# A change to a kernel

A Trainium2 kernel in raw Bass. Each change is traced through the code before it is run; then its result is given, and at the end why.

## The inputs

From the reference program:

~~~python
D_MODEL = 1024
BATCH = 1
SEQ = 2048
DEPTH = 1
DEC_BATCH = 8
DEC_SEQ = 8
PAST_LEN = 16384
PAGE_SIZE = 128
N_MEM = 256
MIX_WIDTH = 2 * D_MODEL
ML_WIDTH = D_MODEL
ML_HEADS = 4
ML_HEAD_DIM = ML_WIDTH // ML_HEADS
CONV_CH = D_MODEL // 2
CONV_K = 3
XA_WIDTH = D_MODEL // 2
XA_HEADS = 4
XA_HEAD_DIM = XA_WIDTH // XA_HEADS
CHUNK = 64
EPS = 1e-6
IN_SIZES = [ML_WIDTH] * 5 + [ML_HEADS, ML_HEADS] + [CONV_CH] * 4 + [XA_WIDTH] * 2
IN_COLS = sum(IN_SIZES)
kernel_name = "hybrid_mlstm_shortconv_memxattn_step"
_drawn_inputs = setup_inputs
def setup_inputs(seed: int = 0) -> dict:
    key = jax.random.key(seed)
    ks = jax.random.split(key, 20)
    nrm = jax.random.normal
    f32 = jnp.float32
    x_prompt = nrm(ks[0], (BATCH, SEQ, D_MODEL), f32)
    x_sample = nrm(ks[1], (DEC_BATCH, DEC_SEQ, D_MODEL), f32)
    state_mlstm_C = 0.05 * nrm(ks[2], (DEPTH, DEC_BATCH, ML_HEADS, ML_HEAD_DIM, ML_HEAD_DIM), f32)
    state_mlstm_n = 0.5 * nrm(ks[3], (DEPTH, DEC_BATCH, ML_HEADS, ML_HEAD_DIM), f32)
    state_mlstm_m = jax.random.uniform(ks[4], (DEPTH, DEC_BATCH, ML_HEADS), f32, 0.0, 4.0)
    state_conv = 0.5 * nrm(ks[5], (DEPTH, DEC_BATCH, CONV_K - 1, CONV_CH), f32)
    cache_mem_k = nrm(ks[6], (DEPTH, DEC_BATCH, N_MEM, XA_HEADS, XA_HEAD_DIM), f32)
    cache_mem_v = nrm(ks[7], (DEPTH, DEC_BATCH, N_MEM, XA_HEADS, XA_HEAD_DIM), f32)
    mem_prompt = nrm(ks[8], (BATCH, N_MEM, D_MODEL), f32)
    g_norm = 1.0 + 0.05 * nrm(ks[9], (DEPTH, D_MODEL), f32)
    w_in = nrm(ks[10], (DEPTH, D_MODEL, IN_COLS), f32) * D_MODEL ** -0.5
    forget_bias = jnp.tile(jnp.linspace(3.0, 6.0, ML_HEADS, dtype=f32), (DEPTH, 1))
    b_if = jnp.concatenate([0.1 * nrm(ks[11], (DEPTH, ML_HEADS), f32),
                            forget_bias + 0.1 * nrm(ks[12], (DEPTH, ML_HEADS), f32)], axis=-1)
    g_head = 1.0 + 0.05 * nrm(ks[13], (DEPTH, ML_WIDTH), f32)
    conv_w = nrm(ks[14], (DEPTH, CONV_K, CONV_CH), f32) * CONV_K ** -0.5
    conv_b = 0.02 * nrm(ks[15], (DEPTH, CONV_CH), f32)
    g_mem = 1.0 + 0.05 * nrm(ks[16], (DEPTH, D_MODEL), f32)
    w_mem_kv = nrm(ks[17], (DEPTH, D_MODEL, 2 * XA_WIDTH), f32) * D_MODEL ** -0.5
    w_out = nrm(ks[18], (DEPTH, MIX_WIDTH, D_MODEL), f32) * MIX_WIDTH ** -0.5
    g_final = 1.0 + 0.05 * nrm(ks[19], (D_MODEL,), f32)
    return {"x_prompt": x_prompt, "x_sample": x_sample,
            "state_mlstm_C": state_mlstm_C, "state_mlstm_n": state_mlstm_n,
            "state_mlstm_m": state_mlstm_m, "state_conv": state_conv,
            "cache_mem_k": cache_mem_k, "cache_mem_v": cache_mem_v,
            "mem_prompt": mem_prompt,
            "g_norm": g_norm, "w_in": w_in, "b_if": b_if, "g_head": g_head,
            "conv_w": conv_w, "conv_b": conv_b, "g_mem": g_mem, "w_mem_kv": w_mem_kv,
            "w_out": w_out, "g_final": g_final}
def setup_inputs(seed=0):
    import zlib
    import numpy as np
    out = dict(_drawn_inputs(seed))
    spreads = {}
    factors = {'g_head': 2.912, 'conv_b': 8.0, 'cache_mem_k': 3.737, 'cache_mem_v': 2.917}
    for name, (base, spread) in spreads.items():
        noise = np.random.default_rng([zlib.crc32(name.encode()), seed]).standard_normal(out[name].shape)
        drawn = base * np.exp(spread * noise) if base else spread * noise
        out[name] = __import__('jax').numpy.asarray(drawn.astype(out[name].dtype))
    for name, factor in factors.items():
        out[name] = (out[name] * factor).astype(out[name].dtype)
    return out
~~~

## The kernel

This version passes the check below. Parts that the changes do not touch are left out, as marked.

~~~python
from contextlib import ExitStack
import concourse.bass as bass
from concourse import mybir
F32 = mybir.dt.float32
F32R = mybir.dt.float32r
ALU = mybir.AluOpType
ACT = mybir.ActivationFunctionType
AX = mybir.AxisListType
P = 128
D = 1024
KD = D // P
T = 2048
DB, DT = 8, 8
# ... lines 14 to 41 left out
def layer(nc, x_prompt, x_sample, st_C, st_n, st_m, st_conv, mem_k, mem_v, mem_prompt,
          g_norm, w_in, b_if, g_head, conv_w, conv_b, g_mem, w_mem_kv, w_out, g_final,
# ... lines 44 to 46 left out
    with ctx:
        S, X, M = (Semaphores(nc, stage) for stage in ("proj", "attend", "recur"))
        ctx.enter_context(nc.allow_non_contiguous_dma(reason="small states and gates change their layout"))
        def dram(name, shape):
            return nc.dram_tensor(name, shape, F32, kind="Internal").ap()
        def sb(c, name, shape, dt=F32, side="left"):
            return c.enter_context(nc.sbuf_tensor(name, shape, dt, side=side))
# ... lines 54 to 61 left out
        bank = [ctx.enter_context(nc.psum_tensor(f"bank{i}", [P, 512], F32)) for i in range(8)]
        ident = sb(ctx, "ident", [P, P])
        columns = gate_columns(lambda *a: sb(ctx, *a))
        def overlay(at, name, shape, dt=F32):
            with ExitStack() as c:
                if at:
                    sb(c, "to_" + name, [P, at // 4])
                return sb(c, name, shape, dt)
        last_y = overlay(0, "last_y", [P, 2, KM, P], F32R)
        raw = sb(ctx, "raw", [P, KD, 512])
# ... lines 72 to 76 left out
        yh, yl = (overlay(137216 + 4 * D * i, name, [P, KM, P], F32R) for i, name in enumerate(("out_yh", "out_yl")))
        block = ctx.enter_context(nc.Block())
        with ExitStack() as c01:
# ... lines 80 to 82 left out
            with ExitStack() as c:
                sb(c, "xl_front", [P, 28 * HALF - (SLOTS + 2) * D])
                rows = sb(c, "rows", [P, SLOTS, D])
                gm, junk = sb(c, "gm", [P, D]), sb(c, "junk", [P, D])
            xl = sb(c01, "xl", [P, 7, 4, HALF], F32R)
            with ExitStack() as c:
                project(nc, block, S, X, lambda *a: sb(c, *a), bank, ident, w, xf, convw, wstage, xh, xl, rows, gm, junk, raw, work, yh, yl,
                        columns, x_prompt, x_sample, g_norm, mem_prompt, g_mem, w_mem_kv, mk_prompt, mv_prompt, w_in, w_out, b_if,
# ... lines 91 to 97 left out
        late_w = tuple(overlay(4 * 4 * D * i, name, [P, 4, D], F32R) for i, name in enumerate(("x_wx_h", "x_wx_l")))
        res = overlay(46080, "x_res", [P, 2, D])
        attend(nc, block, S, X, overlay, bank, w, ident, raw, work, convw, area, nT, mask, smask, kv, late_w, res, yh, yl, wmh, wml,
               work[:, 2104:2112], mem_k, mem_v, mv_prompt, w_out, x_prompt, x_sample, st_n)
        recur(nc, block, X, M, overlay, bank, w, ident, raw, last_y, work, wide, syhl, area, nT, mask, smask, columns, late_w, res, yh, yl,
# ... lines 103 to 112 left out
def row_bcast(v, n):
    return v.partition_broadcast(n)
# ... lines 115 to 124 left out
    at = a - PASS * s
# ... lines 126 to 134 left out
NR = 8
SLOTS = 7
# ... lines 137 to 147 left out
def raw_pairs(raw):
    return raw.ap().rearrange("p k n -> p (k n)").rearrange("p (r k n) -> p r k n", r=2, k=KD)
def pair_weights(w_in, kind, i):
    rows = w_in[0].rearrange("(k p) n -> p k n", p=P)
    if kind in ("u", "cv"):
        first, second = {"u": (1, 2), "cv": (0, 3)}[kind]
        return [(slice(P * j, P * (j + 1)), rows[:, :, COL_CV + a * CC + P * i:COL_CV + a * CC + P * (i + 1)])
                for j, a in enumerate((first, second))]
    at = FIRST_COLUMN[kind] + 2 * P * i
    return [(slice(0, 2 * P), rows[:, :, at:at + 2 * P])]
# ... lines 158 to 186 left out
                self.posted.append(tuple(posts))
                continue
            loads[p] += 16 * len(pair_weights_count(kind))
            self.loaded.append(loads[p])
            self.stored.append([list(x) for x in stores][p])
            for n in stored_rows(kind):
                stores[p][n] += 16 * store_parts(s, kind, i)
            self.posted.append(tuple(posts))
            if kind in ("z", "zx"):
                posts[0] += 2
            elif kind in ("u", "cv"):
                posts[0] += 1
            pairs += 1
        self.stores = stores
        self.posts = posts[0]
def pair_weights_count(kind):
    return (0, 1) if kind in ("u", "cv") else (0,)
def store_parts(s, kind, i):
    if kind == "qk":
        return 1 if i < 4 else 5
    return (4 + (s == PASSES - 1)) if kind in ("v", "o") else 1
def stored_rows(kind):
    return {"u": (), "cv": (0,), "gate": ()}.get(kind, (0, 1))
COUNTS = Counts()
def project(nc, block, S, X, sb, bank, ident, w, xf, convw, wstage, xh, xl, rows, gmem, junk, raw, work, yh, yl, columns, x_prompt, x_sample,
# ... lines 212 to 218 stand in the diff
    snap = sb("snap", [P, 4, HALF])
    stage = sb("stage", [P, 2, 2, PASS])
    xin = sb("xin2", [P, D])
    gx = sb("gx2", [P, D])
    wkv = (*(stage[:, 0].rearrange("p a n -> p (a n)")[:, 0:D], stage[:, 1].rearrange("p a n -> p (a n)")[:, 0:D]),
           snap.ap().rearrange("p a n -> p (a n)")[:, 0:D])
    memT = work[:, 0:KD * NM].rearrange("p (k s) -> p k s", k=KD)
    kvs = work[:, 0:2048].rearrange("p (i n) -> p i n", i=4)
    mkT = xin[:, :].rearrange("p (h s) -> p h s", h=H)
    ss1, sd1, rs1 = (sb(n, [P, NR]) for n in ("ss1", "sd1", "rs1"))
    eps = sb("eps", [P, 1])
    ss = sb("ss2", [P, 6, 2])
    ms = sb("ms2", [P, 6])
    rs = sb("rs2", [P, 6])
    mhalf = sb("mhalf", [P, 1])
    gall = sb("gall", [P, 15, 8])
    graw, gd = gall[:, 0:KD], gall[:, KD:12]
    gate_weights = gall.ap().rearrange("p k n -> p (k n)")
    small = sb("small", [P, 88])
    cw = small[:, 8:20].rearrange("p (a j) -> p a j", a=3)
    cb = small[:, 20:24]
    cst = small[:, 24:88].rearrange("p (b w j) -> p b w j", b=DB, w=2)
    keep = sb("keep", [P, 4, 2])
    cnew = sb("cnew", [P, 1 + DB, 2, 4])
    us = sb("us", [P, DB, 10])
    bif = sb("bif", [P, 1])
    R96 = H * NT + H * DB
    gi, gf, gF, gt, gz, gw = (sb(n, [R96, P]) for n in ("gi", "gf", "gF", "gt", "gz", "gw"))
    gi2, gf2 = gF, gw
    gm = sb("gm1", [R96, 1])
    fl, gl, mn, mprev = (sb(n, [H, NT]) for n in ("fl", "gl", "mn", "mprev"))
    ut = work[:, 0:PASS + 2]
    yc = work[:, PASS + 2:2 * PASS + 2]
# ... lines 252 to 257 stand in the diff
    G = 2 * UNITS_A_PASS + 1
    CN = COUNTS
    LAST_U = JOBS.index((PASSES - 1, "u", 3))
    mkT0, q0, yc0 = (work[:, a:b].rearrange("p (h t) -> p h t", h=4) for a, b in WORK_PARTS)
    pr0 = wstage[:, :].rearrange("p (h t) -> p h t", h=H)
    mx0, nb0, sums0, rsum0 = (work[:, 2048 + H * i:2048 + H * (i + 1)] for i in range(4))
    def row_count(u):
        return P if u < 2 else ROW_TILES[0][u - 2][1]
    def moved(u):
        return sum(1 if x < 2 else len(pieces(0, x - 2)) for x in range(u + 1))
    def backs(u, kh):
        src = bank[2 * (u % 2) + kh].ap().rearrange("p (k n) -> p k n", k=4)
        if u < 2:
            return [(memT[:, 4 * kh:4 * kh + 4, u * P:(u + 1) * P], src)]
        return [(xf[:, HOME[half, kh], :, to:to + n], src[:, :, at:at + n]) for half, to, n, at in pieces(0, u - 2)]
    def place(q):
        return q % UNITS_A_PASS
    def source(q, b):
        r = wraw[:, CN.pair[q] % 2]
        return (r[:, 0:4, 0:P], wt[:, 0], wt[:, 1], r[:, 4:8, 0:P], r[:, 0:4, P:2 * P], r[:, 4:8, P:2 * P], wt[:, 2])[b]
    def next_block(q, i):
        return {0: (2, i - 4), 1: (2, i + 3)}.get(q, (q + 1, i))
    def halves(q, b):
        return wh[:, b], wl[:, b], wl[:, b]
    def made(q, b):
        return 4 * CN.pair[q] + {1: 1, 2: 2, 4: 3, 6: 4}.get(b, 0)
# ... lines 284 to 288 left out
        s, at = q // UNITS_A_PASS, place(q) - after
# ... lines 290 to 293 left out
        to, at = {"qk": (w["qk"], 2 * i), "z": (w["z"], 2 * i),
                  "qx": (w["xa"], 2 * i), "zx": (w["xa"], 4 + 2 * i), "cv": (w["yc"], i)}[kind]
# ... lines 296 to 300 left out
        to = w["vob"][("v", "o", "qk").index(kind), PASS // SQ * s:PASS // SQ * s + groups]
        for b in range(4):
            sp.dma_start(to[:, :, 4 * f + b, :].rearrange("g i j -> i g j"),
                         made[SQ * b:SQ * (b + 1), 0:SQ * groups].rearrange("p (g j) -> p g j", j=SQ)).then_inc(sem, 16)
        if s == PASSES - 1 and kind != "qk":
            sp.dma_start(w["vo"][8 * (kind == "o") + f], made[:, SQ * groups:PASS]).then_inc(sem, 16)
    def outputs(q):
        p = CN.pair[q] % 2
        return [[stage[:, p, n, HALF * half:HALF * (half + 1)] for half in range(2)] for n in range(2)]
    def before_write(eng, q, n):
        r = CN.pair[q]
        p = r % 2
        wait(eng, S[f"stored{p}{n}"], CN.stored[q][n])
        wait(eng, S["post"], CN.posted[q - 1][0] if q else 0)
    def turned_before(s, i):
        return sum(len(pieces(x + 1, j)) for x in range(s + 1) for j in range(6) if (x, j) < (s, i))
    @block.sync
    def _(sp):
        def load_rows(u):
            wait(sp, S["x_turned"], u - SLOTS + 1)
            wait(sp, S["rows_squared"], u - SLOTS + 1)
            src = mem_prompt[0, u * P:(u + 1) * P, :] if u < 2 else x_rows(x_prompt, x_sample, 0, u - 2)
            sp.dma_start(rows[:row_count(u), u % SLOTS, :], src).then_inc(S[f"rows_loaded{u % SLOTS}"], 16)
        def load_kv(k):
            wait(sp, S["wkv_used"], k - 2)
            sp.dma_start(wkv[k % 3], w_mem_kv[0, k * P:(k + 1) * P, :]).then_inc(S[f"wkv_loaded{k % 3}"], 16)
# ... lines 327 to 341 stand in the diff
        sp.dma_start(graw[:, :, :], w_in[0, :, COL_IF:COL_IF + 8].rearrange("(k p) n -> p k n", p=P)).then_inc(S["graw_loaded"], 16)
        sp.wait_ge(S["bif_zero"], 1)
        for half in range(2):
            sp.dma_start(bif[64 * half:64 * half + 8, :], b_if[0].rearrange("(a b) -> a b", b=1)).then_inc(S["bif_loaded"], 16)
        def load(q):
            if q >= N or JOBS[q][1] == "gate":
                return
            r = CN.pair[q]
            if r >= 2:
                old = [x for x in range(q) if JOBS[x][1] != "gate" and CN.pair[x] == r - 2][0]
                sp.wait_ge(S["w_low"], CN.block[old] + 7)
            for cols, src in pair_weights(w_in, *JOBS[q][1:]):
                sp.dma_start(wraw[:, r % 2, :, cols], src).then_inc(S[f"raw_loaded{r % 2}"], 16)
        def store(q):
            if q < 0:
                return
            if JOBS[q][1] == "gate":
                s = JOBS[q][0]
                sp.wait_ge(S["gate_evacuated"], s + 1)
                for j in range(4):
                    at = PASS * s + HALF * (j // 2)
                    sp.dma_start(w["gate"][8 * (j % 2):8 * (j % 2) + 8, at:at + HALF],
                                 gst[32 * j:32 * j + 8, :]).then_inc(S["gate_out"], 16)
                return
            kind, p = JOBS[q][1], CN.pair[q] % 2
            for n in stored_rows(kind)[::-1]:
# ... lines 368 to 397 left out
        def gate_chain(q):
# ... lines 399 to 436 left out
                        gate_stores[0] += 1
                if name == "a":
                    sp.dma_start(w["wc"].rearrange("(r a) -> r a", a=1), gf[:, P - 1:P]).then_inc(S["wc_stored"], 16)
            if at == 23:
                sp.wait_ge(S["wc_stored"], 16)
                sp.dma_start(columns["wcb"][:, :], row_bcast(w["wc"][0:H * NT], P)).then_inc(S["decay_loaded"], 16)
        def conv_states(q):
            if q == G + 21:
                sp.wait_ge(S["crow_ready"], 1)
                sp.dma_start(conv_prompt[0, 0].rearrange("w (j p) -> (w j) p", p=P), crow[0:8, :]).then_inc(S["conv_state_stored"], 16)
                sp.dma_start(conv_sample[0].rearrange("b w (j p) -> (b w j) p", p=P), crow[8:72, :]).then_inc(S["conv_state_stored"], 16)
        def conv_weight(q):
            k = (q - G - 1) // 6
            if q > G and (q - G) % 6 == 1 and k < 4:
                wait(sp, S["wc_low"], k)
                sp.dma_start(wstage[:, :], w_out[0, (KM + k) * P:(KM + k + 1) * P, :]).then_inc(S["wstage_loaded"], 16)
        def next_stage(q):
            if q == N - 2:
                sp.wait_ge(S["post"], CN.posts)
                sources = (w["mkT"], w["xa"][0:H, :, 0:P].rearrange("f p t -> p f t"), w["yc"][:, :, 0:P].rearrange("f p t -> p f t"))
                for (a, b), src in zip(WORK_PARTS, sources):
                    sp.dma_start(work[:, a:b].rearrange("p (h t) -> p h t", h=4), src).then_inc(X["first_inputs"], 16)
            if q >= N - 2:
                p = CN.pair[q] % 2
                sp.wait_ge(S["w_low"], CN.block[q] + 7)
                for k in (2 * p, 2 * p + 1):
                    sp.dma_start(late_weights(raw)[:, k, :], w_out[0, (12 + k) * P:(13 + k) * P, :]).then_inc(X[f"wx_loaded{p}"], 16)
        load(2)
        sp.dma_start(srow[0:8, :], g_head[0].rearrange("(f p) -> f p", p=P)).then_inc(S["small_loaded"], 16)
        sp.dma_start(srow[8:20, :], conv_w[0].rearrange("a (j p) -> (a j) p", p=P)).then_inc(S["small_loaded"], 16)
        sp.dma_start(srow[20:24, :], conv_b[0].rearrange("(j p) -> j p", p=P)).then_inc(S["small_loaded"], 16)
        sp.dma_start(srow[24:88, :], st_conv[0].rearrange("b w (j p) -> (b w j) p", p=P)).then_inc(S["small_loaded"], 16)
        for q in range(N):
            if q + 2 < N and q:
                load(q + 2)
            load_x(q)
            next_stage(q)
            store(q - 1)
            gate_chain(q)
            conv_states(q)
            conv_weight(q)
        def finish():
            store(N - 1)
            for p in range(2):
                for n in range(2):
                    sp.wait_ge(S[f"stored{p}{n}"], CN.stores[p][n] - (16 if p == CN.pair[N - 1] % 2 else 0))
            sp.wait_ge(S["conv_state_stored"], 2 * 16)
            sp.wait_ge(S["decay_loaded"], 16)
            sp.wait_ge(S["gate_stored"], 16 * gate_stores[0])
        finish()
    @block.gpsimd
    def _(pool):
        pool.memset(eps[:, :], EPS).then_inc(S["eps_ready"], 1)
        pool.memset(ident[:, :], 0.0).then_inc(S["ident_zero"], 1)
        pool.wait_ge(S["ident_zero"], 1)
        pool.affine_select(out=ident[:, :], in_=ident[:, :], compare_op=ALU.not_equal, fill=1.0, base=0,
# ... lines 493 to 558 left out
    def _(pe):
# ... lines 560 to 568 left out
        def gates(q):
# ... lines 570 to 574 left out
            for k in range(4):
                for j, (at, x) in enumerate(((0, A11), (4, A12), (0, S1), (KD, A22))):
# ... lines 577 to 579 left out
        def turn(q):
# ... lines 581 to 586 left out
            for k in range(KD):
                m = pe.transpose(bank[6 + k // 4][:, (k % 4) * P:(k % 4) * P + n], xin[:n, k * P:(k + 1) * P], ident[:n, :n])
            m.then_inc(S["x_turned2"], 1)
        def turn_columns(q):
            if q != G + 22:
                return
            pe.wait_ge(S["gate_ws_scaled"], 1)
            pe.wait_ge(S["gate_em"], 1)
            pe.wait_ge(S["gate_scanned"], 1)
            pe.wait_ge(S["gate_evacuated"], PASSES)
            for n, tile in enumerate((gi, gw, gt)):
                m = pe.transpose(bank[6][:, n * R96:(n + 1) * R96], tile[:, :], ident[:R96, :R96])
            for j in range(4):
                for n, tile in enumerate((gi, gw, gt)):
                    m = pe.matmul(bank[7][32 * j:32 * j + DT, 8 * n:8 * n + 8], tile[:, 0:DT],
                                  ident[:R96, H * NT:R96].rearrange("p (h i j) -> p j i h", h=H, i=2)[:, j], start=True,
                                  stop=True, skip_group_check=True)
            m.then_inc(S["columns_turned"], 1)
        def turn_small(q):
            if q != 2:
                return
            pe.wait_ge(S["small_loaded"], 64)
            pe.wait_ge(S["gate_evacuated"], 1)
            pe.transpose(bank[7][:, 0:88], srow, ident[:88, :88]).then_inc(S["small_turned"], 1)
        def turn_states(q):
            if q != G + 18:
                return
            pe.wait_ge(S["post"], CN.posted[LAST_U][0] + 1)
            pe.wait_ge(S["gate_evacuated"], PASSES)
            pe.transpose(bank[7][0:72, 0:P], cnew.ap().rearrange("p s w j -> p (s w j)"), ident[:, :]).then_inc(S["states_turned"], 1)
# ... lines 617 to 622 stand in the diff
                k, st = m // 2, m % 2
                pe.wait_ge(S[f"back{k // 4}"], st + 1)
                pe.wait_ge(S[f"wkv_loaded{k % 3}"], 16 * (k // 3 + 1))
                for kv in range(2):
                    last = pe.matmul(bank[4 + 2 * st + kv][:, :], memT[:, k, st * P:(st + 1) * P],
                                     wkv[k % 3][:, kv * 512:(kv + 1) * 512], start=(k == 0), stop=(k == KD - 1))
                if st:
                    last.then_inc(S["wkv_used"], 1)
            done[0] += steps
        for u in range(NR):
            n, p = row_count(u), u % 2
            if u < 2:
                pe.wait_ge(S[f"rows_loaded{u}"], 16)
            else:
                pe.wait_ge(S["rows_normed"], u - 1)
            if u >= 2:
                pe.wait_ge(S["back0"], moved(u - 2))
                pe.wait_ge(S["back1"], moved(u - 2))
            for k in range(KD):
                m = pe.transpose(bank[2 * p + k // 4][:, (k % 4) * P:(k % 4) * P + n],
# ... lines 643 to 650 stand in the diff
            pe.wait_ge(S["out_dve"], 3 * CN.pair[N - 1])
            for h in range(H):
                m = pe.matmul(bank[h // 2][:, (h % 2) * NM:(h % 2 + 1) * NM], q0[:, h, :], mkT0[:, h, :], start=True, stop=True)
                if h % 2:
                    m.then_inc(X["scores_summed"], 1)
        def turn_mem_keys():
            pe.wait_ge(S["kv_copied"], 4)
            for st in range(2):
                for h in range(H):
                    m = pe.transpose(bank[4 + st][:, h * P:(h + 1) * P], kvs[:, 2 * st, h * P:(h + 1) * P], ident[:, :])
                m.then_inc(S["key_turned"], 1)
        for q in range(N):
            if JOBS[q][1] == "gate":
                if q == 1:
                    turn_mem_keys()
                gates(q)
                continue
            if q == 2:
                pe.wait_ge(S["mkT_ready"], 2)
            r = CN.pair[q]
            b, g, h = (bank[3 * (r % 2) + x][:, 0:HALF] for x in range(3))
            wait(pe, S["snap"], 4 * (r - 1))
            product(q, 0, b, True)
            wait(pe, S["out_dve"], 3 * (r - 2) + 2 if r >= 2 else 0)
            product(q, 1, g, True)
# ... lines 676 to 691 left out
    def _(act):
        def w_high(q, b):
# ... lines 694 to 700 left out
            act.activation(halves(q, b)[0], source(q, b), ACT.Copy).then_inc(S["w_high"], 1)
        def x_high(q, b):
            if first_of_pass(q):
# ... lines 704 to 707 left out
                act.activation(xh[:, b], xf[:, b], ACT.Copy).then_inc(S["x_high"], 1)
        def evacuate(q, i):
# ... lines 710 to 713 left out
            if i in (0, 1, 2, 4):
# ... lines 715 to 720 left out
                act.activation(snap[:, n, :], g if n == 1 else b, ACT.Copy).then_inc(S["snap"], 1)
# ... lines 722 to 730 left out
        def tanh(q, n):
# ... lines 732 to 736 left out
            dst = thc[:, :] if kind == "cv" else th[n]
            act.activation(dst, stage[:, r % 2, n, :], ACT.Tanh, scale=0.5).then_inc(S["tanh_ready"], 1)
# ... lines 739 to 755 left out
        def gate_chain(q):
# ... lines 757 to 767 left out
            if at == 24:
                act.wait_ge(S["columns_turned"], 1)
                for n, name in enumerate(("gc", "wsc", "emc")):
                    act.activation(columns[name][:, :, :], bank[6][:, n * R96:n * R96 + H * NT].rearrange("p (h c) -> p h c", h=H),
                                   ACT.Copy).then_inc(S["columns_made"], 1)
                act.wait_ge(S["gate_set"], 7)
                for j in range(4):
                    rows = slice(32 * j, 32 * j + DT)
                    act.activation(columns["sg"][rows], bank[7][rows, 0:24].rearrange("p (n i h) -> p n i h", n=3, i=2),
                                   ACT.Copy).then_inc(S["columns_made"], 1)
        def small_back(q):
            if q == 3:
                act.wait_ge(S["small_turned"], 1)
                act.activation(small[:, :], bank[7][:, 0:88], ACT.Copy).then_inc(S["small_ready"], 1)
                act.activation(work[:, 2104:2112], bank[7][:, 0:8], ACT.Copy).then_inc(S["small_ready"], 1)
            if q == G + 19:
                act.wait_ge(S["states_turned"], 1)
                act.activation(crow, bank[7][0:72, 0:P], ACT.Copy).then_inc(S["crow_ready"], 1)
        def conv_weight(q):
            at = q - G - 4
            if at >= 0 and at % 6 == 0 and at // 6 < 4:
                k = at // 6
                act.wait_ge(S["wstage_loaded"], 16 * (k + 1))
                act.activation(wch[:, k, :], wstage[:, :], ACT.Copy).then_inc(S["wc_high"], 1)
# ... lines 792 to 795 left out
            s = q // UNITS_A_PASS
            n = ROW_TILES[s + 1][i][1]
            act.wait_ge(S["pool_set"], 2)
            act.wait_ge(S["x_loaded"], 16 * (6 * s + i + 1))
            wait(act, S["x_rstd"], 6 * s + i)
            done = turned_before(s, i)
            wait(act, S["x_back0"], done)
            wait(act, S["x_back1"], done)
            for half in range(2):
                act.activation(bank[6 + half][:n, :], xin[:n, 512 * half:512 * (half + 1)], ACT.Square,
                               accum_out=ss[:n, i, half:half + 1]).then_inc(S["x_squared"], 1)
        def back(q):
            i = turned_tile(q, BACKS)
            if i is None:
                return
            s = q // UNITS_A_PASS
            act.wait_ge(S["x_turned2"], 6 * s + i + 1)
            wait(act, S["x_high"], 7 * (s + 1) if s else 0)
            wait(act, S["x_low"], 7 * (s + 1))
            src = bank[6].ap().rearrange("p (k n) -> p k n", k=4)
            for half, to, n, at in pieces(s + 1, i):
                act.activation(xf[:, HOME[half, 0], :, to:to + n], src[:, :, at:at + n], ACT.Copy).then_inc(S["x_back0"], 1)
        def square_rows(u):
            n, c = row_count(u), slice(u, u + 1)
            act.wait_ge(S[f"rows_loaded{u % SLOTS}"], 16 * (u // SLOTS + 1))
            wait(act, S["rows_squared"], u)
# ... lines 822 to 831 stand in the diff
            else:
# ... lines 833 to 847 stand in the diff
        def memory_out(q, i):
            if q == 0 and i == 3:
                act.wait_ge(S["wkv_used"], KD)
                act.wait_ge(S["rstd_ready"], 2)
                for n in range(4):
                    act.activation(kvs[:, n, :], bank[4 + n][:, :], ACT.Copy, scale=rs1[:, n // 2:n // 2 + 1]).then_inc(S["kv_copied"], 1)
            if q == 0 and i in (3, 5):
                act.wait_ge(S["kv_copied"], 4)
                for n in (i - 3, i - 2):
                    st, kv = n // 2, n % 2
                    dst = (mk_prompt, mv_prompt)[kv][0, 0].rearrange("s h d -> s (h d)")[st * P:(st + 1) * P, :]
                    act.dma_start(dst, kvs[:, n, :]).then_inc(S["kv_stored"], 16)
            if q == 1 and i == 0:
                for st in range(2):
                    act.wait_ge(S["key_turned"], st + 1)
                    act.activation(mkT[:, :, st * P:(st + 1) * P], bank[4 + st].ap().rearrange("p (h s) -> p h s", h=H),
                                   ACT.Copy).then_inc(S["mkT_ready"], 1)
                act.wait_ge(S["mkT_ready"], 2)
                act.dma_start(w["mkT"], mkT).then_inc(S["mkT_stored"], 16)
        def next_stage(q, i):
            if q != N - 1:
                return
            if i == 1:
                act.wait_ge(X["first_inputs"], 48)
                act.activation(yh[:, 0:4, :], yc0, ACT.Copy).then_inc(X["cv_high"], 1)
            if i == 4:
# ... lines 874 to 878 left out
        for q in range(N):
            for i in range(7):
# ... lines 881 to 886 left out
                if i == 3:
                    small_back(q)
                    squares(q)
                    back(q)
# ... lines 891 to 898 left out
    def _(dve):
# ... lines 900 to 913 left out
        def evacuate(q, i):
# ... lines 915 to 919 left out
            out, src, add, n = {3: (c11, h, 0, 0), 5: (c12, g, 2, 1), 6: (c21, h, 3, 0)}[i]
# ... lines 921 to 923 left out
            dve.tensor_tensor(out, src, snap[:, add, :], ALU.add).then_inc(S["out_dve"], 1)
# ... lines 925 to 983 left out
        def gate_conv(q, part):
            p = CN.pair[q] % 2
            b, z = stage[:, p, 0, :], stage[:, p, 1, :]
            if part == 0:
                tanhs[0] += 1
                dve.wait_ge(S["tanh_ready"], tanhs[0])
                ch.step(dve.scalar_tensor_tensor(z, thc[:, :], 1.0, z, ALU.add, ALU.mult))
# ... lines 991 to 1055 left out
        def norm(q):
            i = turned_tile(q, NORMS)
            if i is None:
                return
            s = q // UNITS_A_PASS
            n = ROW_TILES[s + 1][i][1]
            if s == i == 0:
                dve.wait_ge(S["gain_loaded"], 16)
            dve.wait_ge(S["x_rstd"], 6 * s + i + 1)
            dve.scalar_tensor_tensor(xin[:n, :], xin[:n, :], rs[:n, i:i + 1], gx[:n, :], ALU.mult,
                                     ALU.mult).then_inc(S["x_normed"], 1)
        def back(q):
            i = turned_tile(q, BACKS)
            if i is None:
                return
            s = q // UNITS_A_PASS
            dve.wait_ge(S["x_turned2"], 6 * s + i + 1)
            dve.wait_ge(S["gates_summed"], s + 1)
            src = bank[7].ap().rearrange("p (k n) -> p k n", k=4)
            for half, to, n, at in pieces(s + 1, i):
                dve.tensor_copy(xf[:, HOME[half, 1], :, to:to + n], src[:, :, at:at + n]).then_inc(S["x_back1"], 1)
        for tile, value in ((gi, MASKED), (gf, 0.0), (gz, 0.0), (gi2, 0.0), (gf2, 0.0)):
            dve.memset(tile[:, :], value).then_inc(S["gate_set"], 1)
        dve.memset(columns["sg"][:, 0:2], 0.0).then_inc(S["gate_set"], 1)
        dve.memset(columns["sg"][:, 2:3], 1.0).then_inc(S["gate_set"], 1)
        def norm_rows(u):
            n, c = row_count(u), slice(u, u + 1)
            dve.wait_ge(S["std_ready"], u + 1)
            dve.reciprocal(rs1[:n, c], sd1[:n, c]).then_inc(S["rstd_ready"], 1)
# ... lines 1085 to 1105 stand in the diff
        def combine_rows(b):
            at = (S1, S2, S3, S4).index(b)
            if at:
                dve.wait_ge(S["s_ready"], at)
            else:
                dve.wait_ge(S["back0"], moved(NR - 1))
# ... lines 1112 to 1119 stand in the diff
                rows_back(u - 1)
        rows_back(NR - 1)
        combine_rows(S1)
        first_low(0)
        combine_rows(S2)
        combine_rows(S3)
        combine_rows(S4)
        w_low(0, 0)
        for b in range(1, 7):
            first_low(b)
            w_low(0, b)
        dve.wait_ge(S["graw_loaded"], 16)
        dve.wait_ge(S["gall_zero"], 1)
        dve.tensor_tensor(gd[:, :, :], graw[:, 4:8, :], graw[:, 0:4, :], ALU.subtract).then_inc(S["gd_ready"], 1)
        def next_stage(q, i):
            if q != N - 1:
                return
            if i == 2:
                dve.wait_ge(X["cv_high"], 1)
                dve.tensor_tensor(yl[:, 0:4, :], yc0, yh[:, 0:4, :].bitcast(F32), ALU.subtract).then_inc(X["cv_split"], 1)
            if i == 3:
                for n in range(2):
                    dve.wait_ge(X["scores_summed"], n + 1)
                    ch.step(dve.tensor_reduce(mx0[:, 2 * n:2 * n + 2], bank[n].ap().rearrange("p (h s) -> p h s", h=2),
                                              AX.X, ALU.max))
                ch.sync()
# ... lines 1146 to 1152 left out
        for q in range(N):
            for i in range(7):
# ... lines 1155 to 1160 left out
                if i == 3:
                    back(q)
# ... lines 1163 to 1184 left out
def load_rows(sp, w, name, tile, t, sem):
    sp.dma_start(tile, w[name][:, :, t * P:(t + 1) * P].rearrange("f p t -> p f t")).then_inc(sem, 16)
def attend(nc, block, before, S, overlay, bank, w, ident, raw, work, convw, area, nT, mask, smask, kv, late_w, res, yh, yl, wmh, wml, gh,
# ... lines 1188 to 1218 left out
    at = {job: n for n, job in enumerate(jobs)}
# ... lines 1220 to 1235 left out
    def _(sp):
# ... lines 1237 to 1248 left out
        def load_x(t):
            if t < TILES:
                wait(sp, S[f"acc_stored{t % 2}"], 16 * (t // 2))
                src = tile_rows(x_rows, t) if t < NT else x_smp
                sp.dma_start(res[0:width(t), t % 2, :], src).then_inc(S[f"x_loaded{t % 2}"], 16)
# ... lines 1254 to 1306 left out
    def _(pe):
# ... lines 1308 to 1330 left out
        def turn_p(n):
            pe.wait_ge(S["p_ready"], 4 * n + 4)
            wait(pe, S["pT_ready"], 2 * n)
            for g in range(4):
                for s in range(2):
                    m = pe.transpose(bank[TURN[g // 2]][:, (g % 2) * NM + s * P:(g % 2) * NM + (s + 1) * P],
                                     pr[:, g, s * P:(s + 1) * P], ident[:, :])
# ... lines 1338 to 1359 left out
        def turn_pv(i):
# ... lines 1361 to 1363 left out
            for j in range(4):
                m = pe.transpose(bank[SPARE][:, j * P:(j + 1) * P], pvs[:, j, :], ident[:, :])
            m.then_inc(S["s_pv_turned"], 1)
        def turn_n():
            pe.wait_ge(S["s_n_loaded"], 16)
            for d in range(2):
                m = pe.transpose(bank[SPARE][:, d * DB * H:(d + 1) * DB * H], nrow[:, d * P:(d + 1) * P],
                                 ident[:DB * H, :DB * H])
# ... lines 1372 to 1429 left out
    def _(act):
        def wx_high(k):
            act.wait_ge(S[f"wx_loaded{(k - 4) // 2}"], 32)
            act.activation(wxh[k], late_weights(raw)[:, k - 4, :], ACT.Copy).then_inc(S["wx_high"], 1)
        def conv_high(t):
            if t < TILES:
                wait(act, S[f"yc_loaded{t % 2}"], 16 * ((t + 1) // 2))
                wait(act, S["cv_used"], t)
                act.activation(yh[:, 0:4, 0:width(t)], yc[t % 2][:, :, 0:width(t)], ACT.Copy).then_inc(S["cv_high"], 1)
        def xa_high(t):
# ... lines 1440 to 1444 left out
            act.activation(yh[:, 4:8, 0:width(t)], xst[:, :, :] if t < NT else sy[:, :, :], ACT.Copy).then_inc(S["xa_high"], 1)
# ... lines 1446 to 1453 left out
        def p_back(n):
            wait(act, S["pv_summed"], sum(k == "t" for k, _ in jobs[:n]))
            wait(act, S["s_pv_summed"], sum(k == "s" for k, _ in jobs[:n]))
            for i in range(2):
                act.wait_ge(S["p_turned"], 2 * n + i + 1)
                act.activation(pT[:, 2 * i:2 * i + 2, :, :],
                               bank[TURN[i]].ap().rearrange("p (h s t) -> p h s t", h=2, s=2), ACT.Copy).then_inc(S["pT_ready"], 1)
# ... lines 1461 to 1469 left out
        def wm_high(k):
            if 0 <= k < KM:
# ... lines 1472 to 1474 left out
                act.activation(wmh[:, k, :], wst[k % 2], ACT.Copy, scale=gh[:, k:k + 1]).then_inc(S["wm_high"], 1)
# ... lines 1476 to 1486 left out
        for t in range(TILES):
# ... lines 1488 to 1496 left out
            for n in todo:
# ... lines 1498 to 1500 left out
                else:
# ... lines 1502 to 1504 left out
                    act.activation(pvs.rearrange("p j e -> p (j e)"), bank[PV][:, :], ACT.Copy).then_inc(S["s_pv_copied"], 1)
            if t == 0:
                load_keys(0)
                act.wait_ge(S["s_n_turned"], 1)
                act.activation(nT[:, :, :], bank[SPARE][:, 0:2 * DB * H].rearrange("p (d r) -> p d r", d=2),
                               ACT.Copy).then_inc(S["s_n_copied"], 1)
    @block.vector
    def _(dve):
# ... lines 1513 to 1533 left out
        def xa_low(t):
            dve.wait_ge(S["xa_high"], t + 1)
            src = xst[:, :, :] if t < NT else sy[:, :, :]
            dve.tensor_tensor(low(t, 4), src, yh[:, 4:8, 0:width(t)].bitcast(F32),
# ... lines 1538 to 1622 left out
def recur(nc, block, before, S, overlay, bank, w, ident, raw, last_y, work, wide, syhl, area, nT, mask, smask, columns, late_w, res, yh, yl,
# ... lines 1624 to 1714 left out
    def _(sp):
# ... lines 1716 to 1738 left out
        def gates(t):
            if 0 < t < NT:
                sp.wait_ge(S["y_split"], 2 * t)
                load_rows(sp, w, "z", z, t, S["z_loaded"])
# ... lines 1743 to 1761 left out
        load_rows(sp, w, "z", z, 0, S["z_loaded"])
# ... lines 1763 to 1781 left out
        sp.dma_start(gf[:, :], row_bcast(g_final, P)).then_inc(S["gf_loaded"], 16)
# ... lines 1783 to 1817 left out
    def _(pool):
        def ahead(t):
# ... lines 1820 to 1828 left out
            pool.tensor_tensor(nm[:, :, :], br[p][:, 0, :, :], mask[:, :].unsqueeze(1).broadcast_to([P, H, P]),
                               ALU.add).then_inc(S["nm_ready"], 1)
            for h in range(H if t else 0):
                wait(pool, S["num_summed"], 4 * (t - 1) + h + 1 if t >= 2 else 0)
                pool.tensor_tensor(qs[:, 2 * h:2 * h + 2, :], qk[:, p, 2 * h:2 * h + 2, :],
                                   br[p][:, 1, h, :].unsqueeze(1).broadcast_to([P, 2, P]),
                                   ALU.mult).then_inc(S["qs_ready"], 1)
        def ahead_unit(u):
# ... lines 1837 to 1841 left out
            pool.tensor_tensor(sqs[:, :, :], sq[:, p, :, :], sbr[:, p, 1, :].unsqueeze(1).broadcast_to([P, 2, SG]),
                               ALU.mult).then_inc(S["s_qs_ready"], 1)
        steps = [0]
        def power(ready, value, ss, ms, out, scale, done):
# ... lines 1846 to 1849 left out
            n = out.shape[1]
# ... lines 1851 to 1879 left out
    def _(pe):
        def turn_keys(t):
# ... lines 1882 to 1889 left out
            for i in range(8):
                m = pe.transpose(bank[1 + i // 4][:, (i % 4) * P:(i % 4 + 1) * P], qk[:, p, 8 + i, :], ident[:, :])
# ... lines 1892 to 1991 left out
        def unit_turn_vo(u):
# ... lines 1993 to 1995 left out
            for a in range(4):
                m = pe.transpose(bank[3][:, a * P:(a + 1) * P], svo[a], ident[:, :])
            m.then_inc(S["s_vo_turned"], 1)
        def turn_y(t):
# ... lines 2000 to 2003 left out
            for i in range(8):
                m = pe.transpose(bank[3 + i // 4][:, (i % 4) * P:(i % 4 + 1) * P],
                                 th[t % 2][:, i * P:(i + 1) * P], ident[:, :])
                if i % 4 == 3:
                    m.then_inc(S["y_turned"], 1)
        def turn_n():
            pe.wait_ge(S["C_updated"], updates_before(NT))
            pe.wait_ge(S["s_y_out"], 2 * UNITS)
            for d in range(2):
                m = pe.transpose(bank[SPARE][:DB * H, d * P:(d + 1) * P], nT[:, d, :], ident[:, :])
            m.then_inc(S["s_n_back"], 1)
        def unit_front(t, u):
# ... lines 2016 to 2019 left out
            for d in range(2):
                pe.transpose(bank[SPARE][:, d * P:(d + 1) * P], skp[:, p, d, :], ident[:, :])
# ... lines 2022 to 2041 left out
        def unit_turn_y(t, u):
            pe.wait_ge(S["s_y_ready"], u + 1)
            wait(pe, S["C_updated"], updates_before(t + 1))
            for d in range(2):
                m = pe.transpose(bank[SPARE][:, d * P:(d + 1) * P], so[:, u % 2, d * P:(d + 1) * P], ident[:, :])
# ... lines 2047 to 2100 left out
    def _(act):
# ... lines 2102 to 2107 left out
        def keys(t):
            if t >= NT:
                return
            if t >= SQUARES_FROM:
                act.wait_ge(S["keys_turned"], t - SQUARES_FROM + 1)
                for h in range(H):
                    act.activation(kw[t % 2][:, h, :], kw[t % 2][:, h, :], ACT.Copy, scale=wsc[:, h, t:t + 1]).then_inc(S["kw_ready"], 1)
# ... lines 2115 to 2117 left out
            for h in range(H):
                act.wait_ge(S["k_turned"], 2 * t + h // 2 + 1)
                act.activation(kw[t % 2][:, h, :], bank[1 + h // 2][:, (h % 2) * HD:(h % 2 + 1) * HD], ACT.Copy,
# ... lines 2121 to 2139 left out
        def unit_vo_back(u):
# ... lines 2141 to 2145 left out
            act.activation(sv[:, p, 0:HD], bank[3][:, 0:HD], ACT.Copy).then_inc(S["s_v_ready"], 1)
            act.activation(so[:, p, :], bank[3][:, HD:2 * HD], ACT.Tanh, scale=0.5).then_inc(S["s_vo_ready"], 1)
        def y_high(t):
# ... lines 2149 to 2155 left out
            for i in range(2):
                act.wait_ge(S["y_gated"], 2 * t + i + 1)
                act.activation(split_y(t)[0][:, 4 * i:4 * i + 4, :], z[:, 4 * i:4 * i + 4, :], ACT.Copy).then_inc(S["y_high"], 1)
# ... lines 2159 to 2161 left out
        def unit_front(u):
# ... lines 2163 to 2169 left out
            act.activation(skw[:, :, :], bank[SPARE][:, 0:2 * P].rearrange("p (d x) -> p d x", d=2), ACT.Copy,
# ... lines 2171 to 2204 left out
        act.activation(syh, sy, ACT.Copy).then_inc(S["s_y_high"], 1)
        act.wait_ge(S["s_n_back"], 1)
        act.activation(nrow[:, :], bank[SPARE][:DB * H, 0:HD], ACT.Copy).then_inc(S["s_n_out"], 1)
# ... lines 2208 to 2227 left out
    def _(dve):
# ... lines 2229 to 2333 left out
        def update(t, j):
            dve.wait_ge(S["dC_summed"], updates_before(t) + j + 1)
            if j == 8:
                (i, h), p = unit(back_of(t)), back_of(t) % 2
                n = sC[p][:, :, :, HD]
                ch.step(dve.tensor_tensor(n, n, swcb[:, h, 4 * i:4 * i + 4].unsqueeze(2).broadcast_to([P, 4, 2]), ALU.mult))
# ... lines 2340 to 2452 left out
        dve.tensor_tensor(fold, ident[:, 0:TS], ident[:, TS:P], ALU.add).then_inc(S["fold_set"], 1)
# ... lines 2454 to 2469 left out
_INS = ["x_prompt", "x_sample", "state_mlstm_C", "state_mlstm_n", "state_mlstm_m", "state_conv", "cache_mem_k",
        "cache_mem_v", "mem_prompt", "g_norm", "w_in", "b_if", "g_head", "conv_w", "conv_b", "g_mem", "w_mem_kv",
# ... lines 2472 to 2474 left out
def kernel(**inputs):
# ... lines 2476 to 2480 left out
    args = [nc.dram_tensor(n, a.shape, F32, kind="ExternalInput").ap() for n, a in arrays.items()]
    args += [nc.dram_tensor(f"out_{i}", s, F32, kind="ExternalOutput").ap() for i, s in enumerate(_OUTS)]
# ... lines 2483 to 2485 left out
~~~

## The check

Each version is built for the chip and then run in the instruction-level simulator with its race detector on. The run must end, and the outputs must be finite and agree with the reference within bounds. A version can fail by a data race, a semaphore race, a deadlock, NaN or inf, wrong values, a read of memory that it has not written, or a refusal by the build. The simulator fills memory that was never written with NaN and refuses most reads of bytes that still belong to an earlier tile.

## Change 1, to the kernel above

~~~diff
--- before.py
+++ after.py
@@ -212,7 +212,7 @@
             g_norm, mem_prompt, g_mem, w_mem_kv, mk_prompt, mv_prompt, w_in, w_out, b_if,
             g_head, conv_w, conv_b, st_conv, st_m, conv_prompt, conv_sample, m_prompt, m_sample):
     wch, wcl = convw[:, 0], convw[:, 1]
-    gcol = gmem[:, 0:KD]
+    gcol = gmem[:, 0:2 * KD]
     wraw = raw_pairs(raw)
     wt = sb("wt", [P, 3, 4, P])
     wh, wl = sb("wh", [P, 7, 4, P], F32R), sb("wl", [P, 7, 4, P], F32R)
@@ -252,6 +252,7 @@
     th = (work[:, 0:PASS], work[:, PASS + 2:2 * PASS + 2])
     thc = sb("thc", [P, PASS])
     crow = thc[0:72, 0:P]
+    grow = thc[0:2 * KD, 0:P]
     srow = gt[0:88, :]
     gst = work[:, 0:HALF]
     N = len(JOBS)
@@ -327,15 +328,12 @@
         load_rows(0)
         load_rows(1)
         load_kv(0)
+        load_kv(1)
         load_rows(2)
-        sp.dma_start(gx[:, :], row_bcast(g_norm[0], P)).then_inc(S["gain_loaded"], 16)
         load_rows(3)
-        load_rows(4)
-        load_kv(1)
-        load_rows(5)
-        load_rows(6)
         load_kv(2)
-        load_rows(7)
+        for u in range(4, NR):
+            load_rows(u)
         sp.dma_start(wraw[:, 0, :, :], pair_weights(w_in, *PAIRS[0])[0][1]).then_inc(S["raw_loaded0"], 16)
         for k in range(3, KD):
             load_kv(k)
@@ -617,6 +615,8 @@
         pe.wait_ge(S["ident_ready"], 1)
         for k in range(WARM):
             pe.transpose(bank[7][:, 0:P], ident[:, :], ident[:, :])
+        pe.wait_ge(S["gains_loaded"], 32)
+        pe.transpose(bank[7][:, 0:2 * KD], grow, ident[:2 * KD, :2 * KD]).then_inc(S["gains_turned"], 1)
         done = [0]
         def key_values(steps):
             for m in range(done[0], done[0] + steps):
@@ -643,8 +643,8 @@
                                  rows[:n, u % SLOTS, k * P:(k + 1) * P], ident[:n, :n])
             m.then_inc(S["x_turned"], 1)
             if u:
-                key_values(2 if u == 1 else 1)
-        key_values(2 * KD - NR)
+                key_values(3 if u == 1 else 1)
+        key_values(2 * KD - NR - 1)
         def first_scores():
             pe.wait_ge(X["first_inputs"], 48)
             pe.wait_ge(S["snap"], 4 * CN.pair[N - 1])
@@ -822,10 +822,6 @@
             act.activation(junk[:n, :], rows[:n, u % SLOTS, :], ACT.Square, accum_out=ss1[:n, c]).then_inc(S["rows_squared"], 1)
             act.wait_ge(S["rows_squared"], u + 1)
             act.activation(sd1[:n, c], ss1[:n, c], ACT.Sqrt, scale=1.0 / D, bias=eps[:n, :]).then_inc(S["std_ready"], 1)
-        def rows_back(u):
-            act.wait_ge(S["x_turned"], u + 1)
-            for dst, src in backs(u, 0):
-                act.activation(dst, src, ACT.Copy).then_inc(S["back0"], 1)
         def first_high(b):
             if b in (S1, S2, S3, S4):
                 act.wait_ge(S["s_ready"], {S1: 1, S2: 2, S3: 3, S4: 4}[b])
@@ -833,15 +829,13 @@
                 act.wait_ge(S["back0"], moved(NR - 1))
                 act.wait_ge(S["back1"], moved(NR - 1))
             act.activation(xh[:, b], xf[:, b], ACT.Copy).then_inc(S["x_high"], 1)
-        act.dma_start(gcol, g_mem[0].rearrange("(k p) -> p k", p=P)).then_inc(S["gm_loaded"], 16)
+        for n, g in enumerate((g_mem, g_norm)):
+            act.dma_start(grow[KD * n:KD * (n + 1), :], g[0].rearrange("(k p) -> k p", p=P)).then_inc(S["gains_loaded"], 16)
         act.wait_ge(S["eps_ready"], 1)
         act.activation(sd1[:, 0:1], eps[:, :], ACT.Sqrt).then_inc(S["sqrt_table"], 1)
         act.wait_ge(S["sqrt_table"], 1)
         for u in range(NR):
             square_rows(u)
-            if u > 2:
-                rows_back(u - 1)
-        rows_back(NR - 1)
         for b in range(7):
             first_high(b)
             w_high(0, b)
@@ -1085,21 +1079,15 @@
             if u < 2:
                 return
             dve.wait_ge(S["rstd_ready"], u + 1)
-            if u == 2:
-                dve.wait_ge(S["gain_loaded"], 16)
-            dve.scalar_tensor_tensor(rows[:n, u % SLOTS, :], rows[:n, u % SLOTS, :], rs1[:n, c], gx[:n, :],
-                                     ALU.mult, ALU.mult).then_inc(S["rows_normed"], 1)
-        def memory_back(u):
-            dve.wait_ge(S["x_turned"], u + 1)
-            dve.wait_ge(S["gm_loaded"], 16)
-            for kh in range(2):
-                (dst, src), = backs(u, kh)
-                dve.tensor_tensor(dst, src, gcol[:, 4 * kh:4 * kh + 4].unsqueeze(2).broadcast_to([P, 4, P]),
-                                  ALU.mult).then_inc(S[f"back{kh}"], 1)
+            dve.tensor_scalar(rows[:n, u % SLOTS, :], rows[:n, u % SLOTS, :], rs1[:n, c], None,
+                              ALU.mult).then_inc(S["rows_normed"], 1)
         def rows_back(u):
             dve.wait_ge(S["x_turned"], u + 1)
-            for dst, src in backs(u, 1):
-                dve.tensor_copy(dst, src).then_inc(S["back1"], 1)
+            for kh in range(2):
+                at = 4 * kh + KD * (u >= 2)
+                for dst, src in backs(u, kh):
+                    dve.tensor_tensor(dst, src, gcol[:, at:at + 4].unsqueeze(2).broadcast_to(src.shape),
+                                      ALU.mult).then_inc(S[f"back{kh}"], 1)
         def first_low(b):
             dve.wait_ge(S["x_high"], b + 1)
             dve.tensor_tensor(xl[:, b], xf[:, b], xh[:, b].bitcast(F32), ALU.subtract).then_inc(S["x_low"], 1)
@@ -1112,8 +1100,11 @@
                 dve.wait_ge(S["back1"], moved(NR - 1))
             first, second, op = ((S3, A22, ALU.add), (S1, A11, ALU.subtract), (A11, S3, ALU.subtract), (A12, S2, ALU.subtract))[at]
             dve.tensor_tensor(xf[:, b], xf[:, first], xf[:, second], op).then_inc(S["s_ready"], 1)
+        dve.wait_ge(S["gains_turned"], 1)
+        dve.tensor_copy(gcol, bank[7][:, 0:2 * KD]).then_inc(S["gains_ready"], 1)
+        dve.wait_ge(S["gains_ready"], 1)
         for u in range(2):
-            memory_back(u)
+            rows_back(u)
         for u in range(NR):
             norm_rows(u)
             if u > 2:
~~~

### Trace

1. The hunks in order.
 - `gcol` widens from `gmem[:, 0:8]` to `gmem[:, 0:16]`.
 - `grow = thc[0:16, 0:P]` is a new name on existing bytes.
 - Sync queue: `load_kv(1)` and `load_kv(2)` move earlier, rows 4 to 7 follow, and the DMA into `gx` with `S["gain_loaded"]` goes away.
 - PE: a wait on `gains_loaded` 32 and a transpose of `grow` into bank 7, columns 0:16, with `gains_turned`.
 - PE: `key_values` takes 3 steps at u=1, and the tail takes `2 * KD - NR - 1`.
 - ACT: `rows_back` (x_turned, banks 0 and 2, back0) is removed. Two small DMAs into `grow` replace the `gcol` load and `gm_loaded`.
 - DVE: the norm becomes `tensor_scalar` without `gx`. `memory_back` merges into `rows_back`, which now does both halves. A copy of bank 7 to `gcol` is added with `gains_ready`.

2. Who writes `gcol` before its first read? Two ACT-queue DMAs fill `grow` rows 0:8 (`g_mem`) and 8:16 (`g_norm`). Each adds 16, and the PE waits for 32, the complete total, so an intermediate count cannot pass. The transpose takes [16, 128] to [128, 16] with `ident[:16, :16]`, after `ident_ready`. DVE waits `gains_turned`, copies, and waits `gains_ready` before reading. Column k holds features 128k to 128k+127. `at = 4 * kh + KD * (u >= 2)` gives 0, 4 for memory and 8, 12 for x; the last slice is 12:16, inside 16. The layout matches the transposed rows.

3. Does bank 7 collide? `key_values` uses `bank[4 + 2 * st + kv]`, so m=1 (k=0, st=1) writes banks 6 and 7. Before that it waits for `back0 >= 2`. DVE increments back0 only in `rows_back`, which comes after its wait on `gains_ready`. The copy from bank 7 has then completed. The warm-up transposes and the new one share the PE, whose PSUM writes land in issue order. The question closes on the `back0` wait.

4. Do the key/value steps add up? u=1 gives 3, u=2 to 7 give 6, and the tail gives 16-8-1=7: 16 steps in all. At u=1, m=2 is k=1, st=0, which needs `wkv_loaded1` 16 from the early `load_kv(1)`. At u=5, m=6 is k=3, st=0, which needs `wkv_loaded0` 32; `load_kv(3)` needs `wkv_used` 1, from m=1. At u=7, m=8 is k=4, st=0, which needs `back1 >= 1` and `wkv_loaded1` 32; `load_kv(4)` needs `wkv_used` 2, from m=3. The queue reaches these after `load_rows(7)`, which needs only `x_turned` 1 and `rows_squared` 1. No cycle appears.

5. Can the merged `rows_back` deadlock against the PE? First trips: PE u=0 posts x_turned 1, and u=1 posts 2 before its `key_values`; DVE then posts back0 and back1 up to 2. PE u=2 needs `rows_normed` 1 and `moved(0)` = 1. DVE reaches `norm_rows(2)` after both memory tiles. A middle trip: DVE does `norm_rows(4)`, then `rows_back(3)` waiting x_turned 4. PE u=3 needed `rows_normed` 2, from `norm_rows(3)`, already done. Last: PE u=7 needs `rows_normed` 6, given by `norm_rows(7)`, and `moved(5)`, given by `rows_back(5)` on the previous trip. DVE afterwards takes x_turned 7 and 8. Each half posts one increment per piece, so the totals still equal `moved(NR - 1)`.

6. Are the new operands legal? `tensor_tensor` reads one PSUM tensor and SBUF `gcol`, one PSUM input as the Trainium skill's PSUM page allows for VectorE. `broadcast_to(src.shape)` follows the piece width. The `tensor_scalar` has an fp32 `[P, 1]` scalar at `rs1[:n, c]`, and DVE waits `rstd_ready` u+1 after its own reciprocal.

7. Does `gm` lie under `xl`? The front spacer plus 9·D of rows, gm and junk equals `28 * HALF`, the size of `xl`, so `gcol` shares bytes with late `xl` blocks. `first_low` writes `xl` on DVE after `rows_back(NR - 1)`, and each `first_low` waits for `x_high`. ACT posts the first x_high only after waiting the final back0 and back1, so all reads of `gcol` are complete. The rows are released too: DVE waited x_turned 8 and the last std_ready.

8. Is `grow` overwritten early? It sits in `thc`. Its printed writers are the two DMAs, the later "cv" tanh and the `crow` copy. That tanh is issued on ACT in the job loop, behind waits that follow `x_high`, therefore behind back0 and behind `gains_turned`. `crow` is later still. This closes.

9. ACT lost its waits on `x_turned` and its reads of banks 0 and 2. `first_high` still waits `back0` and `back1` for `moved(NR - 1)`. `combine_rows` waits `back0` and `back1` before its reads. Bank reuse by the products therefore follows the DVE reads through the high and low parts of x.

10. What used the removed `gx` DMA? Two readers existed. The one in `norm_rows` is removed. The one in `norm(q)` stays:
 `if s == i == 0: dve.wait_ge(S["gain_loaded"], 16)`
 followed by `dve.scalar_tensor_tensor(xin[:n, :], xin[:n, :], rs[:n, i:i + 1], gx[:n, :], ...)`.
 This is the path for the x tiles of passes after the first, unchanged by the diff.

11. Is there another writer of `gx`, or another increment of `gain_loaded`? The removed line `sp.dma_start(gx[:, :], row_bcast(g_norm[0], P)).then_inc(S["gain_loaded"], 16)` is the only one printed. The new DMAs write `grow` and increment `gains_loaded`, a different name. `gx` comes from `sb("gx2", [P, D])`, its own tile, with no alias in the `wkv` or `mkT` lines. The body of the sync queue's `load_x` is left out. A second load there would have been redundant in the passing code, since one load already filled the tile, and the diff adds none. On the printed lines `gain_loaded` stays at 0.

12. What happens at run time? The first x tile of the next pass is turned within pass 0: `s = q // UNITS_A_PASS` = 0, i = 0. DVE reaches `norm(q)` and waits for 16 on a semaphore at 0. Then `x_normed` never rises and DVE's in-order queue stops. It posts no more `out_dve`, which the PE needs through `3 * (r - 2) + 2`, and the other engines run dry behind it. The read of unwritten `gx` lies behind this wait and is never issued.

13. Ranking. The new bank 7 copy, the merged backs and the reordered loads close on their waits. The orphaned wait on `gain_loaded` is met on every schedule, before any use of the empty `gx`. The forecast is a hang in DVE's first `norm`, with the omitted sync lines the only reservation.

Verdict before the run: it deadlocks (chance of passing: 5 in 100).

### Result

The version deadlocked.

~~~text
DeadlockException: Deadlock detected!
simulate(): machine quiescent with 22 timeline(s) still parked — deadlock:
  Core 0: DVE is stuck at I-16206 (EventSemaphore, just before kernel.py:1059): gain_loaded_proj (Sem207) is 0 and must be >= 16. Nothing found on this core adds to it.
  Core 0: ACT is stuck at I-12498 (EventSemaphore, just before kernel.py:721): product_proj (Sem174) is 35 and must be >= 36. P
~~~

## Trying a fix

Steps 10 to 12 found this: DVE's message, `gain_loaded_proj` 0 against 16 at line 1059, is the wait in `norm(q)`. The repair must supply the fill of `gx` and its 16; ACT's `product_proj` 35 against 36 fits the stall behind it. The message is cut after that.

~~~diff
--- before.py
+++ after.py
@@ -336,4 +336,5 @@
             load_rows(u)
         sp.dma_start(wraw[:, 0, :, :], pair_weights(w_in, *PAIRS[0])[0][1]).then_inc(S["raw_loaded0"], 16)
+        sp.dma_start(gx[:, :], row_bcast(g_norm[0], P)).then_inc(S["gain_loaded"], 16)
         for k in range(3, KD):
             load_kv(k)
~~~

The load returns `gain_loaded` to 16 before `norm(0)` reads `gx`, and the first rows still use `gcol`. `gx` has its own tile and no earlier user, so the later place on the sync queue needs no wait. No count elsewhere changes. The remaining risk is a fault after the first `norm` that the deadlock hid, such as a reuse of `thc` or `gcol` in left-out lines. Chance of passing: 91 in 100.

The patched version passed the check.

The run passed and confirms that the missing fill and increment were the fault; the patched version was not run on a chip. The patch cures it and gives up only the removal of the `gx` load, which now precedes `load_kv(3)`. A place after that loop, ahead of the job loop, would likely serve too. The forecast's `norm(0)` guesses at `NORMS`, which is left out; the code shows only `s == i == 0`. The tie to `product_proj` also rests on left-out lines.

## Why change 1 failed

A wait needs an increment that can reach its value, and a buffer needs a fill for as long as any reader remains. Both rules come from the code and the message. Before the change one DMA on the sync queue did both for `norm(q)`: it filled `gx` and raised the semaphore. Deleting the wait alone would have left `gx` unwritten (not run).

A chip would be harmed too. The Trainium skill's page on debugging hangs names unsatisfiable semaphore waits as a cause of hangs (not run on a chip).

The trace in hindsight. The forecast was right. Steps 10 and 11 decided it: the reader and its wait remain in `norm(q)`, and the only printed increment is removed. The key/value count in step 4 holds on a recount.

The result settles the doubt in step 11 about the left-out body of `load_x`, since nothing found on the core adds to `gain_loaded`. Step 8 also rested on left-out lines, for the place where the "cv" tanh is called; the waits of `first_high` on `back0` and `back1` are printed ahead of the job loop. The patched version keeps the bank 7 copy, merged `rows_back` and reordered loads, so its passing run gives no sign against steps 2 to 9.

To carry over. When a change moves one use of a buffer to a new source and deletes the load, search every remaining reader of that buffer and every wait on the load's semaphore, in later phases as well. A new semaphore with a similar name does not meet the old wait.
